# A change to a kernel

A Trainium2 kernel in raw Bass. Each change is traced through the code before it is run; then its result is given, and at the end why.

## The inputs

From the reference program:

~~~python
D_MODEL = 1024
BATCH = 1
SEQ = 1024
DEPTH = 1
DEC_BATCH = 8
DEC_SEQ = 1
PAST_LEN = 2048
PAGE_SIZE = 128
N_HEADS = 16
HEAD_DIM = 64
N_KV_HEADS = 4
GROUP = N_HEADS // N_KV_HEADS
ATTN_WIDTH = N_HEADS * HEAD_DIM
KV_WIDTH = N_KV_HEADS * HEAD_DIM
WINDOW = 128
ATTN_BLOCK = WINDOW
ATTN_SCALE = HEAD_DIM ** -0.5
NEG_BIG = -1e30
SGU_CHUNK = 128
SGU_WIDTH = D_MODEL
SGU_GROUPS = 8
SGU_GROUP_DIM = SGU_WIDTH // SGU_GROUPS
D_FF = 4 * D_MODEL
EPS = 1e-6
IN_SIZES = (SGU_WIDTH, SGU_WIDTH, ATTN_WIDTH, KV_WIDTH, KV_WIDTH, D_MODEL, D_MODEL)
IN_WIDTH = sum(IN_SIZES)
IN_OFFSETS = tuple(int(o) for o in np.cumsum(IN_SIZES)[:-1])
kernel_name = "hybrid_gated_sgu_swa_decoder_step"
_drawn_inputs = setup_inputs
def setup_inputs(seed: int = 0) -> dict:
    key = jax.random.key(seed)
    ks = jax.random.split(key, 20)
    nrm = lambda k, shape, scale: jax.random.normal(k, shape, jnp.float32) * scale
    gain = lambda k, shape: 1.0 + nrm(k, shape, 0.02)
    cache_shape = (DEPTH, DEC_BATCH, WINDOW, N_KV_HEADS, HEAD_DIM)
    return {
        "x_prompt": nrm(ks[0], (BATCH, SEQ, D_MODEL), 1.0),
        "x_sample": nrm(ks[1], (DEC_BATCH, DEC_SEQ, D_MODEL), 1.0),
        "cache_k_win": nrm(ks[2], cache_shape, 1.0),
        "cache_v_win": nrm(ks[3], cache_shape, 1.0),
        "ln1_g": gain(ks[4], (DEPTH, D_MODEL)),
        "w_in": nrm(ks[5], (DEPTH, D_MODEL, IN_WIDTH), D_MODEL ** -0.5),
        "sgu_norm_g": gain(ks[6], (DEPTH, SGU_WIDTH)),
        "sgu_w": nrm(ks[7], (DEPTH, SGU_GROUPS, SGU_CHUNK, SGU_CHUNK), 0.5 * SGU_CHUNK ** -0.5),
        "sgu_b": 1.0 + nrm(ks[8], (DEPTH, SGU_GROUPS, SGU_CHUNK), 0.1),
        "attn_sinks": nrm(ks[9], (DEPTH, N_HEADS), 1.0),
        "w_oa": nrm(ks[10], (DEPTH, SGU_WIDTH, D_MODEL), SGU_WIDTH ** -0.5),
        "w_ob": nrm(ks[11], (DEPTH, ATTN_WIDTH, D_MODEL), ATTN_WIDTH ** -0.5),
        "w_out": nrm(ks[12], (DEPTH, D_MODEL, D_MODEL), D_MODEL ** -0.5),
        "ln2_g": gain(ks[13], (DEPTH, D_MODEL)),
        "w_up": nrm(ks[14], (DEPTH, D_MODEL, D_FF), D_MODEL ** -0.5),
        "w_down": nrm(ks[15], (DEPTH, D_FF, D_MODEL), D_FF ** -0.5),
        "lnf_g": gain(ks[16], (D_MODEL,)),
    }
def setup_inputs(seed=0):
    import zlib
    import numpy as np
    out = dict(_drawn_inputs(seed))
    spreads = {}
    factors = {'ln1_g': 2.717, 'sgu_norm_g': 19.523, 'ln2_g': 3.099, 'lnf_g': 23.461, 'attn_sinks': 5.943}
    for name, (base, spread) in spreads.items():
        noise = np.random.default_rng([zlib.crc32(name.encode()), seed]).standard_normal(out[name].shape)
        drawn = base * np.exp(spread * noise) if base else spread * noise
        out[name] = __import__('jax').numpy.asarray(drawn.astype(out[name].dtype))
    for name, factor in factors.items():
        out[name] = (out[name] * factor).astype(out[name].dtype)
    return out
~~~

## The kernel

This version passes the check below. Parts that the changes do not touch are left out, as marked.

~~~python
from contextlib import ExitStack
import concourse.bass as bass
from concourse import mybir
from concourse.alu_op_type import AluOpType as ALU
F32 = mybir.dt.float32
F32R = mybir.dt.float32r
ACT = mybir.ActivationFunctionType
ds = bass.ds
class Chain:
    def __init__(self, eng, sem):
        self.eng, self.sem, self.n, self.local, self.outer = eng, sem, 0, 0, []
    def link(self, instruction):
# ... lines 13 to 19 left out
        before, per = self.outer.pop()
        assert self.local == per, self.local
        self.n, self.local = before + turns * per, 0
def build_trunk(nc, x_prompt, x_sample, cache_k, cache_v, ln1_g, w_in, sgu_norm_g, sgu_w, sgu_b,
                sinks, w_oa, w_ob, w_out, ln2_g, w_up, w_down, lnf_g,
                y_prompt, y_sample, k_win_p, v_win_p, k_win_s, v_win_s, sgu_v_s, x_keep, xn_keep, h_keep):
    P = 128
    SEQ, D = x_prompt.shape[1], x_prompt.shape[2]
    NB = x_sample.shape[0]
    T = SEQ + NB
    NT = 3
    TN = T // NT
    KT = D // P
    NBLK = SEQ // P
    NTOK = NBLK + 1
    W, NG, HD = cache_k.shape[2], cache_k.shape[3], cache_k.shape[4]
    H = sinks.shape[1]
# ... lines 37 to 41 left out
    ROWS = [P] * NBLK + [NB]
# ... lines 43 to 57 left out
    with ExitStack() as ctx:
# ... lines 59 to 73 left out
        xn_hi = place("xn_hi", [P, KT, T], F32R, r_0)
        xn_lo = place("xn_lo", [P, KT, T], F32R, r_0b)
# ... lines 76 to 78 left out
        x_stage = place("x_stage", [P, NTOK, D], F32, r_1)
# ... lines 80 to 96 left out
        xg = place("xg", [P, 3, KT, P], F32, r_2 + 4 * D)
# ... lines 98 to 100 left out
        x_t = place("x_t", [P, KT, T], F32, r_3)
# ... lines 102 to 119 left out
        HT = T // 2
        HN = HT // 2
        MH = KT // 2
        MW = MH * P
        wbuf = [place(f"wbuf{n}", [P, MH, MW], F32, at_) for n, at_ in enumerate(
            (r_3 + 8 * MH * HT + 4 * MH * MW + 4 * NB * HPG, r_3 + 8 * MH * HT, r_0b, r_0b + 4 * MH * MW, r_raw))]
        t_0 = place("t_0", [P, MH, HT], F32, r_0b + 8 * MH * MW)
        t_1 = place("t_1", [P, MH, HT], F32, r_0b + 8 * MH * MW + 4 * MH * HT)
        gv_row = place("gv_row", [P, D], F32, r_0b + 8 * MH * MW)
        bb = place("bb", [P, GS, P], F32, r_0b + 8 * MH * MW + 4 * D)
        vn = place("vn", [P, 2, D], F32, r_0b + 8 * MH * MW + 4 * MH * HT)
        wp_hi = place("wp_hi", [P, 2, MH, 2 * P], F32R, r_whi)
        wp_lo = place("wp_lo", [P, 2, MH, 2 * P], F32R, r_wlo)
        ident = sb("ident", [P, P])
        ones = sb("ones", [P, P])
        g1, g2 = sb("g1", [P, KT]), sb("g2", [P, KT])
        ssq, var, rstd = sb("ssq", [P, NTOK]), sb("var", [P, NTOK]), sb("rstd", [P, NTOK])
        mhalf = sb("mhalf", [P, NTOK])
        slopes, nsink = sb("slopes", [P, H]), sb("nsink", [P, H])
# ... lines 139 to 142 left out
        r_dec = region(4 * NB * H + 4 * NG * NB)
        q_dec = place("q_dec", [HD, NB, H], F32, r_dec)
        k_dec, v_dec = place("k_dec", [HD, NG, NB], F32, r_dec + 4 * NB * H), sb("v_dec", [HD, NG, NB])
        wt_dec = place("wt_dec", [NB, GS, NB], F32, r_dec)
        wt00 = place("wt00", [NB, GS], F32, r_dec + 4 * NB * H)
        r_s = region(4 * T + 8 * MH * HT)
# ... lines 149 to 158 left out
        sq_tmp = place("sq_tmp", [P, 2, HT], F32, r_s)
        rstd_b = place("rstd_b", [P, T], F32, r_s)
        xp_hi = [place(f"xp_hi{n}", [P, MH, HT], F32R, at_) for n, at_ in enumerate((r_3, r_s + 4 * T))]
        xp_lo = [place(f"xp_lo{n}", [P, MH, HT], F32R, at_ + 4 * MH * HT) for n, at_ in enumerate((r_3, r_s + 4 * T))]
        tmp = place("tmp", [P, D], F32, r_s + 4 * T)
# ... lines 164 to 169 stand in the diff
            return slice(t * P, t * P + ROWS[t])
        def sem(name):
            return ctx.enter_context(nc.semaphore(name))
        w_loaded = [sem("w_loaded0"), sem("w_loaded1")]
        w_hi_ready, w_split = sem("w_hi_ready"), sem("w_split")
        job_done = sem("job_done")
        bank_done, bank_hi, bank_free, gate_free = sem("bank_done"), sem("bank_hi"), sem("bank_free"), sem("gate_free")
        small_in, g1_in = sem("small_in"), sem("g1_in")
        const_ready = sem("const_ready")
# ... lines 179 to 185 stand in the diff
        scores_ready, scores_masked = sem("scores_ready"), sem("scores_masked")
        exp_done, rden_done, probs_ready, probs_turned = sem("exp_done"), sem("rden_done"), sem("probs_ready"), sem("probs_turned")
        pt_a, pt_v = sem("pt_a"), sem("pt_v")
        pv_done = sem("pv_done")
        o_moved = sem("o_moved")
# ... lines 191 to 200 left out
        xn_kept = [sem(f"xn_kept{n}") for n in range(3)]
# ... lines 202 to 211 left out
        xp_hi_ready, xp_split = sem("xp_hi_ready"), sem("xp_split")
# ... lines 213 to 259 left out
        def quarter(x, kh, th, n):
            return x[:, MH * kh + 2 * n:MH * kh + 2 * n + 2, th * HT:(th + 1) * HT]
# ... lines 262 to 279 left out
        def out_slot(x, i, p):
            mh, th = OUT_AT[i]
            return x[:, MH * mh + p, th * HT:(th + 1) * HT].rearrange("p (b t) -> p b t", b=2)
        def c_half(x, m):
            mh, th = C_ORDER[m // 2]
            return x[:, MH * mh + 2 * (m % 2):MH * mh + 2 * (m % 2) + 2, th * HT:(th + 1) * HT]
# ... lines 286 to 290 left out
        def keep_half(x, m):
            mh, th = C_ORDER[m // 2]
            row = (MH * mh + 2 * (m % 2)) * P
            return x[row:row + 2 * P, th * HT:(th + 1) * HT].rearrange("(k p) t -> p k t", p=P)
        @block.sync
        def _(sp):
# ... lines 297 to 306 stand in the diff
                    sp.dma_start(dst, src).then_inc(w_loaded[s], 16)
# ... lines 308 to 325 stand in the diff
                    sp.dma_start(dst[0, :, 0:W - 1].rearrange("b t g d -> b (t g d)"),
                                 src[0, :, 1:W].rearrange("b t g d -> b (t g d)")).then_inc(win_stored, 16)
            with sp.Fori(0, KT // 2) as i:
                for s in range(2):
                    load_block(i * 2 + JB + s, s, w_in, 0, i * 2 * P + s * P + OGB)
            def load_quarter(g, name):
# ... lines 332 to 334 left out
                row, col = row + kh * MH * P, col + mh * MW
                sp.dma_start(wbuf[roles(g)[name[:2]]][:, :, :],
                             w[row:row + MW, col:col + MW].rearrange("(k p) n -> p k n", p=P)).then_inc(wb_loads(g, name)[0], 16)
            def bring(g, x, kept, quarter_, landed):
                kh, th = quarter_
                if quarter_ == (1, 1):
                    sp.wait_ge(xp_split, 2 * 7 * (g + 1))
# ... lines 342 to 344 left out
                sp.dma_start(x[:, MH * kh:MH * kh + MH, cols],
                             kept[MH * P * kh:MH * P * (kh + 1), cols].rearrange("(k p) t -> p k t", p=P)).then_inc(landed[quarter_], 16)
# ... lines 347 to 352 left out
            sp.wait_ge(job_done, JW + 1)
            load_quarter(0, "21")
            load_quarter(0, "22")
            for g in range(NM):
                for w in range(14):
                    if g == G_OB and w in (9, 10, 11, 12):
                        bring(g, xn, xn_keep, ((1, 0), (0, 0), (0, 1), (1, 1))[w - 9], xn_in)
# ... lines 360 to 368 left out
                    if g == G_U and w == 0:
                        sp.wait_ge(vn_ready, NTOK)
                        sp.dma_start(sgu_v_s[0, :, 0, :], vn[0:NB, NBLK % 2, :]).then_inc(vs_stored, 16)
# ... lines 372 to 389 left out
                    if g == G_V and w == 10:
                        sp.wait_ge(xp_split, 2 * (7 * G_V + 6))
                        sp.dma_start(gv_row[:, :], sgu_norm_g.to_broadcast([P, D])).then_inc(gain_in, 16)
                        sp.dma_start(bb[:, :, :].rearrange("p g t -> p (g t)"),
                                     sgu_b.rearrange("a g t -> a (g t)").to_broadcast([P, GS * P])).then_inc(gain_in, 16)
            sp.wait_ge(xp_split, 2 * 7 * (NM - 1))
            sp.dma_start(gf_row[:, :], lnf_g.rearrange("(a n) -> a n", a=1).to_broadcast([P, D])).then_inc(gf_in, 16)
            for t in range(NTOK):
                sp.wait_ge(y_ready, t + 1)
                dst = y_prompt[0, t * P:(t + 1) * P, :] if t < NBLK else y_sample[:, 0, :]
                sp.dma_start(dst, y_t[0:ROWS[t], t % YS, :]).then_inc(y_stored[t % YS], 16)
            for s in range(YS):
                sp.wait_ge(y_stored[s], 16 * ((NTOK + YS - 1 - s) // YS))
# ... lines 403 to 406 left out
        def _(pool):
            chain = Chain(pool, chain_p)
            pool.sem_inc(w_split, 2)
            pool.sem_inc(job_done, 1)
            pool.sem_inc(bank_free, NT)
# ... lines 412 to 419 left out
            for t in range(NTOK):
                r = ROWS[t]
                pool.wait_ge(sq_done, t + 1)
                chain.link(nc.gpsimd.tensor_scalar(var[0:r, t:t + 1], ssq[0:r, t:t + 1], 1.0 / D, EPS,
                                                   ALU.mult, ALU.add))
                nc.gpsimd.tensor_tensor(rstd[0:r, t:t + 1], var[0:r, t:t + 1], mhalf[0:r, 0:1],
                                        ALU.pow).then_inc(rstd_done, 1)
# ... lines 427 to 432 stand in the diff
                nc.gpsimd.tensor_tensor(xg[:, t % 3, :, 0:r], x_t[:, :, toks(t)],
                                        g1[:, :].unsqueeze(2).to_broadcast([P, KT, r]), ALU.mult).then_inc(xg_done, 1)
            for h in range(H):
                nc.gpsimd.memset(slopes[:, h:h + 1], 2.0 ** (-8.0 * (h + 1) / H))
            nc.gpsimd.memset(ones[:, :], 1.0)
# ... lines 438 to 444 left out
            def unit(u, slot, b):
# ... lines 446 to 448 left out
                nc.gpsimd.tensor_tensor(p, p, rden[:, slot, :].unsqueeze(2).to_broadcast([P, HPG, 2 * P - lo]),
                                        ALU.mult).then_inc(probs_ready, 1)
            pool.wait_ge(nsink_ready, 1)
            def bias(g):
                nc.gpsimd.tensor_copy(nsink_g[:, :], nsink[:, g * HPG:(g + 1) * HPG])
                nc.gpsimd.tensor_tensor(
                    abias[:, :, :], dist8[:, :].unsqueeze(1).to_broadcast([P, HPG, 2 * P]),
                    slopes[:, g * HPG:(g + 1) * HPG].unsqueeze(2).to_broadcast([P, HPG, 2 * P]),
                    ALU.mult).then_inc(abias_ready, 1)
            bias(0)
            for u in range(NU):
                if u % NBLK == NBLK - 1 and u + 1 < NU:
                    pool.wait_ge(scores_masked, u + 1)
                    bias(u // NBLK + 1)
                unit(u, u % 2, u % NBLK)
# ... lines 464 to 539 left out
            for t in range(NTOK):
                r = ROWS[t]
                pool.wait_ge(y_sq, t + 1)
                chain.link(nc.gpsimd.tensor_scalar(var[0:r, t:t + 1], ssq[0:r, t:t + 1], 1.0, EPS, ALU.mult, ALU.add))
# ... lines 544 to 546 left out
        def _(act):
            def copy(dst, src):
                return nc.scalar.activation(dst, src, ACT.Copy)
            def copy_scaled(dst, src, scale):
                return nc.scalar.activation(dst, src, ACT.Copy, scale=scale)
            with nc.allow_non_contiguous_dma(reason="gains to partitions, 4 KB"):
# ... lines 553 to 555 left out
            def w_high(j):
                act.wait_ge(w_loaded[j % 2], j // 2 * 32 + 32)
                if j >= 2:
                    act.wait_ge(job_done, j)
                copy(w_hi[:, j % 2], raw[:, j % 2]).then_inc(w_hi_ready, 1)
            def high(t):
                r = ROWS[t]
# ... lines 563 to 581 stand in the diff
                cols = slice(b * TN, (b + 1) * TN)
                act.wait_ge(*((bank_done, 2 * j + b + 1) if b < 2 else (job_done, j + 2)))
                if j >= JB:
                    copy(gate_b[:, j - JB, cols], ps[:, b, 0:TN]).then_inc(bank_hi if n < NS else gate_free, 1)
                    return
                par, pair = j // 3 % 2, j % 3 - 1
                if pair < 0:
                    copy(kv_t[par][:, cols], ps[:, b, 0:TN])
                    for half in range(2):
                        last = copy(k_hi[par][half * HD:(half + 1) * HD, cols], ps[0:HD, b, 0:TN])
                else:
                    for half in range(2):
                        last = copy(q_st[par][0:HD, 2 * pair + half, cols], ps[half * HD:(half + 1) * HD, b, 0:TN])
                last.then_inc(bank_hi, 1)
            def exps(u):
                slot, lo = u % 2, P if u % NBLK == 0 else 0
# ... lines 598 to 603 left out
            def move_pt(u):
# ... lines 605 to 607 left out
                copy(p_t[:, 1, :, :], ps[:, 4 + 2 * (u % 2), :].rearrange("p (h q) -> p h q", h=HPG)).then_inc(pt_a, 1)
            def out(u):
                g, b = u // NBLK, u % NBLK
                act.wait_ge(pv_done, u + 1)
                copy(b_all[:, 2 * g:2 * g + 2, b * P:(b + 1) * P],
                     ps[:, 7, 0:2 * P].rearrange("p (t q) -> p t q", t=2)).then_inc(o_moved, 1)
            w_high(1)
            for n in range(3 * NT):
                if n == NT:
                    for slot in range(3):
                        act.wait_ge(xn_kept[slot], 3 * 16)
                bank_high(n)
                if n in (2, 5):
                    w_high(n // NT + 2)
            act.wait_ge(x_kept, 16)
# ... lines 623 to 643 left out
            for dst, src in ((ck, cache_k), (cv, cache_v)):
                act.dma_start(dst[:, :, :], src[0].rearrange("b w g d -> w b (g d)")).then_inc(cache_in, 16)
# ... lines 646 to 649 left out
            for b in range(NB):
# ... lines 651 to 653 left out
                copy(ck_t[:, b % 2, :, :], ps[0:HD, 6 + b % 2, :].rearrange("p (g w) -> p g w", g=NG)).then_inc(dk_moved, 1)
# ... lines 655 to 668 left out
            def w_high_piece(h):
                g, i, q = h // 14, h // 2 % 7, h % 2
                act.wait_ge(*((job_done, JW + h) if h < 2 else (prod_done, 2 * (h - 1))))
# ... lines 672 to 677 left out
                copy(wp_hi[:, h % 2], w_source(g, i, q)).then_inc(wp_hi_ready, 1)
            def x_high(n, half):
# ... lines 680 to 699 left out
                copy(xp_hi[n % 2][:, 2 * half:2 * half + 2, :], x_source(g, i, half)).then_inc(xp_hi_ready, 1)
# ... lines 701 to 729 left out
            def square(m):
                th = C_ORDER[m // 2][1]
                act.wait_ge(*c_moved(G_OUT, m))
                if m in (0, 4):
                    dst = sq_acc[:, :, th * HT:(th + 1) * HT]
                    act.wait_ge(xp_split, 2 * (7 * G_OUT + 6) + 1)
                else:
                    dst = sq_tmp[:, :, :]
                    act.wait_ge(sq_added, (1, 2, 3, 5, 6, 7).index(m))
                nc.scalar.activation(dst, c_half(res, m), ACT.Square).then_inc(sq_ready, 1)
            act.wait_ge(db_ready, 1)
            with nc.allow_non_contiguous_dma(reason="one number of each group"):
                act.dma_start(wt00[:, :], sgu_w[0, :, 0, 0:1].rearrange("g s -> s g").to_broadcast([NB, GS])).then_inc(gain_in, 16)
# ... lines 743 to 748 left out
            for h in range(HALVES):
# ... lines 750 to 763 left out
                if g == G_OB and w < KT:
# ... lines 765 to 768 left out
                if g == G_V and w == 13:
                    for t in range(NTOK):
                        r, bank = ROWS[t], 2 * (t % 2)
# ... lines 772 to 776 left out
                        nc.scalar.activation(vn[0:r, t % 2, :].rearrange("p (a b) -> p a b", a=2), ps[0:r, bank:bank + 2, :],
# ... lines 778 to 780 left out
            for t in range(NTOK):
                r, bank = ROWS[t], 2 * (t % 4)
# ... lines 783 to 785 left out
                nc.scalar.activation(y_junk[0:r, :, :], ps[0:r, bank:bank + 2, :], ACT.Square, scale=float(D) ** -0.5,
                                     accum_out=ssq[0:r, t:t + 1]).then_inc(y_sq, 1)
        @block.vector
        def _(dve):
            chain = Chain(dve, chain_v)
            tt, ts, cp = nc.vector.tensor_tensor, nc.vector.tensor_scalar, nc.vector.tensor_copy
# ... lines 792 to 807 stand in the diff
                dve.wait_ge(bank_hi, n + 1)
                if j >= JB:
                    dve.sem_inc(bank_free, 1)
                    return
                par, g, pair = j // 3 % 2, j // 3, j % 3 - 1
                dec = slice(TN - NB, TN)
                for half in range(2):
                    rows = slice(half * HD, (half + 1) * HD)
                    if pair < 0:
                        last = tt(k_lo[par][rows, cols], ps[0:HD, b, 0:TN], k_hi[par][rows, cols].bitcast(F32), ALU.subtract)
                    else:
                        h = 2 * pair + half
                        last = tt(q_st[par][HD:P, h, cols], ps[rows, b, 0:TN], q_st[par][0:HD, h, cols].bitcast(F32), ALU.subtract)
                        if b == NT - 1:
                            last = cp(q_dec[:, :, g * HPG + h], ps[rows, b, dec])
                if pair < 0 and b == NT - 1:
                    cp(k_dec[:, g, :], ps[0:HD, b, dec])
                    last = cp(v_dec[:, g, :], ps[HD:P, b, dec])
                last.then_inc(bank_free, 1)
            def mask(u):
                slot, lo = u % 2, P if u % NBLK == 0 else 0
# ... lines 829 to 831 left out
                if u % NBLK == 0:
                    dve.wait_ge(abias_ready, u // NBLK + 1)
                cp(prob[:, slot, :, 2 * P], nsink_g[:, :])
# ... lines 835 to 844 left out
            def move_pt(u):
# ... lines 846 to 848 left out
                if u % NBLK == 0:
                    dve.sem_inc(pt_v, 1)
                else:
                    cp(p_t[:, 0, :, :], ps[:, 3 + 2 * (u % 2), :].rearrange("p (h q) -> p h q", h=HPG)).then_inc(pt_v, 1)
            def move_v(g, n):
                dve.wait_ge(kv_turned, 3 * g + n + 1)
                if n == 1:
                    if g >= 1:
                        dve.wait_ge(tail_out, 64 * g)
                    cp(kv_tail[:, 0, :], ps[:, 7, 3 * P:4 * P]).then_inc(tail_ready, 1)
# ... lines 859 to 861 left out
            dve.wait_ge(small_in, 32)
            ts(nsink[:, :], nsink[:, :], -1.0, None, ALU.mult).then_inc(nsink_ready, 1)
# ... lines 864 to 867 left out
            for u in range(NU):
# ... lines 869 to 878 left out
                if b == 2:
                    dve.wait_ge(kv_turned, 3 * g + 3)
                    cp(kv_tail[0:NB, 1, :], ps[0:NB, 7, 0:P]).then_inc(tail_ready, 1)
# ... lines 882 to 897 left out
            tt(prod_t[:, :, :].rearrange("p b (g h) -> p b g h", g=NG), q_dec[:, :, :].rearrange("p b (g h) -> p b g h", g=NG),
               k_dec[:, :, :].rearrange("p g b -> p b g").unsqueeze(3).to_broadcast([HD, NB, NG, HPG]),
               ALU.mult).then_inc(dprod_ready, 1)
            split_lo(JB + 5, 1)
            dve.wait_ge(dst_done, NB)
            cp(st_sb[:, :], ps[:, 5, 0:P]).then_inc(dst_moved, 1)
# ... lines 904 to 911 left out
            ts(dself[:, :], ident[:, :], dprob[:, W:W + 1], None, ALU.mult).then_inc(dprobs, 1)
            split_lo(JB + 7, 1)
            dve.wait_ge(dp_turned, 1)
            cp(dp_t[:, :, :].rearrange("p b h -> p (b h)"), ps[:, 3, 0:P]).then_inc(dp_moved, 1)
# ... lines 916 to 927 left out
            def w_low_piece(h):
                g, i, q = h // 14, h // 2 % 7, h % 2
                dve.wait_ge(wp_hi_ready, h + 1)
                tt(wp_lo[:, h % 2], w_source(g, i, q), wp_hi[:, h % 2].bitcast(F32), ALU.subtract).then_inc(wp_split, 1)
            def x_low(n, half):
                two = slice(2 * half, 2 * half + 2)
                dve.wait_ge(xp_hi_ready, 2 * n + half + 1)
                tt(xp_lo[n % 2][:, two, :], x_source(n // 7, n % 7, half), xp_hi[n % 2][:, two, :].bitcast(F32),
                   ALU.subtract).then_inc(xp_split, 1)
            def out_dve(h):
# ... lines 938 to 940 left out
                for p in (2 * (h % 2), 2 * (h % 2) + 1):
# ... lines 942 to 948 left out
                    tt(slot, slot, banks(p), ALU.subtract if minus else ALU.add).then_inc(out_v, 1)
            def finish_up(g, m):
# ... lines 951 to 953 left out
                nc.vector.scalar_tensor_tensor(
                    out=c, in0=c, scalar=0.0, in1=rstd_b[:, th * HT:(th + 1) * HT].unsqueeze(1).to_broadcast([P, 2, HT]),
                    op0=ALU.max, op1=ALU.mult).then_inc(fin_v, 1)
            def finish_a(m):
                dve.wait_ge(*act_done(G_U, m))
                a_ = c_half(mix, m)
                tt(a_, a_, c_half(gate, m), ALU.mult).then_inc(fin_v, 1)
            def finish_ob(m):
                mh, n = C_ORDER[m // 2][0], m % 2
                dve.wait_ge(*c_moved(G_OB, m))
                dve.wait_ge(gate_ready, MH * mh + 2 * n + 2)
                c = c_half(gate, m)
                tt(c, c, c_half(gate_b, m), ALU.mult).then_inc(fin_v, 1)
            def finish_oa(m):
# ... lines 968 to 970 left out
                tt(c, c, c_half(gate, m), ALU.mult).then_inc(fin_v, 1)
            def blocks(g, n):
                return [[quarter(x_of[g], kh, th, n) for th in range(2)] for kh in range(2)]
            def x_sum1(g, n):
                b = blocks(g, n)
                if g == G_OB:
                    dve.wait_ge(job_done, JW + 1)
# ... lines 978 to 980 left out
                elif g == G_U:
                    dve.wait_ge(mix_ready, NTOK)
# ... lines 983 to 986 left out
                tt(x_source(g, 5, n), b[0][0], b[0][1], ALU.subtract).then_inc(t_added, 1)
            def x_sum2(g, n):
# ... lines 989 to 991 left out
                elif g == G_U:
                    dve.wait_ge(vs_stored, 16)
                    dve.wait_ge(mixed, NTOK)
                dve.wait_ge(t_added, t_count(g, 1 + n))
                nc.vector.scalar_tensor_tensor(out=x_source(g, 2, n), in0=b[1][1], scalar=-1.0, in1=x_source(g, 5, n),
                                               op0=ALU.mult, op1=ALU.subtract).then_inc(t_added, 1)
            def x_sum3(g, n):
                b = blocks(g, n)
                tt(x_source(g, 3, n), b[1][1], b[0][1], ALU.subtract).then_inc(t_added, 1)
            def x_sum4(g, n):
                b = blocks(g, n)
                nc.vector.scalar_tensor_tensor(out=x_source(g, 4, n), in0=x_source(g, 2, n), scalar=-1.0, in1=b[1][0],
                                               op0=ALU.mult, op1=ALU.subtract).then_inc(t_added, 1)
# ... lines 1005 to 1029 left out
            cp(wt[:, :, :], ps[:, 6:8, :].rearrange("p a (g q) -> p (a g) q", q=P)).then_inc(wt_ready, 1)
            w_low_piece(0)
            def scale_v(t):
                r, bank = ROWS[t], 2 * (t % 2)
                dve.wait_ge(v_rstd, t + 1)
                dve.wait_ge(v_sq, t + 1)
                nc.vector.scalar_tensor_tensor(
                    out=vn[0:r, t % 2, :].rearrange("p (a b) -> p a b", a=2), in0=ps[0:r, bank:bank + 2, :],
                    scalar=rstd[0:r, t:t + 1], in1=gv_row[0:r, :].rearrange("p (a b) -> p a b", a=2),
                    op0=ALU.mult, op1=ALU.mult).then_inc(vn_ready, 1)
            def move_mixed(t):
                r, bank = ROWS[t], 4 + 2 * (t % 2)
# ... lines 1042 to 1045 left out
            for h in range(HALVES):
# ... lines 1047 to 1051 left out
                if (g, w) == (G_UP, 3):
                    for n, (bank, t0, t1) in enumerate(RB):
                        dve.wait_ge(rb_ready, n + 1)
                        w_ = min(t1 * P, T) - t0 * P
                        cp(rstd_b[:, t0 * P:t0 * P + w_], ps[:, bank, 0:w_]).then_inc(rb_moved, 1)
# ... lines 1057 to 1070 left out
                for e, m in finished(g, w):
                    if e == G_U:
                        if m == 0:
                            dve.wait_ge(mix_ready, NTOK)
# ... lines 1075 to 1079 left out
                if (g, w) == (G_V, 13):
                    out_dve(h)
                    dve.wait_ge(gain_in, 3 * 16)
                    for t in range(NTOK):
                        if t < 2:
                            scale_v(t)
                    for t in range(NTOK):
                        move_mixed(t)
                        if t + 2 < NTOK:
# ... lines 1089 to 1091 left out
            for t in range(NTOK):
                r, bank = ROWS[t], 2 * (t % 4)
# ... lines 1094 to 1096 left out
                nc.vector.scalar_tensor_tensor(
                    out=y_t[0:r, t % YS, :].rearrange("p (a b) -> p a b", a=2), in0=ps[0:r, bank:bank + 2, :],
                    scalar=rstd[0:r, t:t + 1], in1=gf_row[0:r, :].rearrange("p (a b) -> p a b", a=2),
                    op0=ALU.mult, op1=ALU.mult).then_inc(y_ready, 1)
        @block.tensor
        def _(pe):
# ... lines 1103 to 1120 stand in the diff
            pe.wait_ge(const_ready, 1)
            def spread(t):
                pe.wait_ge(rstd_done, t + 1)
                if t >= 2:
# ... lines 1125 to 1144 stand in the diff
                    pe.wait_ge(bank_free, n0 + NT + 6 + ((b + 1) * P - 1) // TN + 1)
                pe.wait_ge(pt_a, u + 1)
                pe.wait_ge(pt_v, u + 1)
                keys = slice((b - 1) * P + lo, (b + 1) * P)
                for h in range(HPG):
                    c = (h % 2) * 2 * P
                    for n, k_ in enumerate((k_hi[par], k_lo[par])):
# ... lines 1152 to 1154 left out
            def turn_probs(u, b):
                pe.wait_ge(probs_ready, u + 1)
                for kb in range(1 if b == 0 else 0, 2):
                    for h in range(HPG):
                        last = turn(ps[:, 3 + 2 * (b % 2) + kb, h * P:(h + 1) * P], prob[:, b % 2, h, kb * P:(kb + 1) * P])
                last.then_inc(probs_turned, 1)
            def values(u, par, b):
                pe.wait_ge(pt_a, u + 3)
                pe.wait_ge(pt_v, u + 3)
                pe.wait_ge(o_moved, u + 1)
                first = 1 if b == 0 else 0
                for kb in range(first, 2):
                    for odd in range(2):
                        last = mm(ps[odd * HD:(odd + 1) * HD, 7, 0:2 * P], v_dup[par][:, b - 1 + kb, :],
# ... lines 1169 to 1175 stand in the diff
                for par in range(2):
                    g, u0 = gp * 2 + par, gp * 2 * NBLK + par * NBLK
                    n0 = gp * 6 * NT + par * 3 * NT
                    def next_bank(m):
                        bank(gp * 6 + 3 * par + 3 + m // NT, n0 + 3 * NT + m, (par + 1 + m // NT) % 2, m % NT)
                    scores(u0, n0, par, 0)
                    next_bank(0)
                    for b in range(NBLK):
                        if b + 1 < NBLK:
                            scores(u0 + b + 1, n0, par, b + 1)
                        if b < 2:
                            pe.wait_ge(o_moved, u0 + b + 1)
                            for t in range(4):
                                last = turn(ps[:, 7, t * P:(t + 1) * P], kv_t[par][:, (4 * b + t) * P:(4 * b + t + 1) * P])
                            last.then_inc(kv_turned, 1)
                        if b == 2:
                            pe.wait_ge(o_moved, u0 + b + 1)
                            turn(ps[0:NB, 7, 0:P], kv_t[par][:, SEQ:T]).then_inc(kv_turned, 1)
# ... lines 1194 to 1200 left out
            def gate_bank(m):
                if m < NT:
                    pe.wait_ge(bank_free, NS + m + 1)
                else:
                    pe.wait_ge(gate_free, m - NT + 1)
                n = NS + m
                bank(n // NT, None, n // NT % 2, n % NT)
# ... lines 1208 to 1211 left out
            for b in range(NB + 1):
                if b < NB:
                    if b >= 2:
                        pe.wait_ge(dk_moved, b - 1)
                    for g in range(NG):
                        last = turn(ps[0:HD, 6 + b % 2, g * P:(g + 1) * P], ck[:, b, g * HD:(g + 1) * HD])
# ... lines 1218 to 1246 left out
            for m in range(10, 15):
                gate_bank(m)
                if m == 12:
                    pe.wait_ge(sgu_masked, 1)
                    pe.wait_ge(db_ready, 1)
                    for g in range(GS):
                        last = turn(ps[:, 6 + g // 4, (g % 4) * P:(g % 4 + 1) * P], sgu_raw[:, g, :])
                    last.then_inc(wt_turned, 1)
            pe.wait_ge(gate_free, 15)
            def sums(bank):
                pe.wait_ge(sq_added, 6)
                pe.wait_ge(sq_ready, 8)
                for t in range(NTOK):
                    for row in range(2):
                        last = mm(ps[0:ROWS[t], bank, t:t + 1], sq_acc[:, row, toks(t)], ones[:, 0:1],
                                  start=(row == 0), stop=(row == 1))
                return last
            def turn_v(t):
                r, bank = ROWS[t], 2 * (t % 2)
                pe.wait_ge(*act_done(G_V, 3 if t < 4 else 7))
                pe.wait_ge(*(moved(G_V, 6, t) if t < 2 else (vn_ready, t - 1)))
                for k in range(KT):
                    last = turn(ps[0:r, bank + k // 4, (k % 4) * P:(k % 4 + 1) * P], mix[:, k, toks(t)])
                last.then_inc(vt_turned, 1)
            def mix_v(t):
                r, bank = ROWS[t], 4 + 2 * (t % 2)
                pe.wait_ge(vn_ready, t + 1)
                pe.wait_ge(*(moved(G_V, 6, 2 + t) if t < 2 else (mix_ready, t - 1)))
                for g in range(GS):
                    w_ = wt[:, g, :] if t < NBLK else wt_dec[:, g, :]
                    last = mm(ps[:, bank + g // 4, (g % 4) * P:(g % 4) * P + r], vn[0:r, t % 2, g * P:(g + 1) * P], w_,
                              start=True, stop=True)
                last.then_inc(mixed, 1)
            def product(g, i, p):
# ... lines 1281 to 1283 left out
                if n > 0:
                    pe.wait_ge(*(moved(g, i - 1, p) if i > 0 else moved(g - 1, 6, p)))
                if n == 0 and p == 2:
                    pe.wait_ge(wt_ready, 1)
                if n == 7 * G_U:
# ... lines 1289 to 1299 stand in the diff
                last.then_inc(prod_done, 1)
            def turn_y(t):
                r, bank = ROWS[t], 2 * (t % 4)
                if t < 4:
                    pe.wait_ge(*moved(NM - 1, 6, t))
# ... lines 1305 to 1307 left out
                for k in range(KT):
                    last = turn(ps[0:r, bank + k // 4, (k % 4) * P:(k % 4 + 1) * P], res[:, k, toks(t)])
                last.then_inc(y_turned, 1)
            for n in range(7 * NM):
                for p in range(4):
# ... lines 1313 to 1320 left out
                    if n == 7 * G_V + 6 and p == 3:
                        turn_v(1)
                        for t in range(NTOK):
                            mix_v(t)
                            if t + 2 < NTOK:
# ... lines 1326 to 1329 left out
                    if n == 7 * G_UP + 1 and p == 1:
                        pe.wait_ge(rs_ready, 1)
                        for m, (bank, t0, t1) in enumerate(RB):
                            if m >= 2:
                                pe.wait_ge(rb_moved, m - 1)
                            for t in range(t0, t1):
                                last = spread_rstd(ps[:, bank, (t - t0) * P:(t - t0) * P + ROWS[t]], t)
                            last.then_inc(rb_ready, 1)
            for t in range(2, NTOK):
                turn_y(t)
_INS = ["x_prompt", "x_sample", "cache_k_win", "cache_v_win", "ln1_g", "w_in", "sgu_norm_g", "sgu_w", "sgu_b",
        "attn_sinks", "w_oa", "w_ob", "w_out", "ln2_g", "w_up", "w_down", "lnf_g"]
# ... lines 1342 to 1362 left out
~~~

## The check

Each version is built for the chip and then run in the instruction-level simulator with its race detector on. The run must end, and the outputs must be finite and agree with the reference within bounds. A version can fail by a data race, a semaphore race, a deadlock, NaN or inf, wrong values, a read of memory that it has not written, or a refusal by the build. The simulator fills memory that was never written with NaN and refuses most reads of bytes that still belong to an earlier tile.

## Change 1, to the kernel above

~~~diff
--- before.py
+++ after.py
@@ -164,6 +164,10 @@
         ps = ctx.enter_context(nc.psum_tensor("ps", [P, 8, 512], F32))
         def pset(s, rows=slice(0, P)):
             return ps[rows, 3 * s:3 * s + 3, 0:TN]
+        KA = 5
+        def turned(t):
+            first = 2 + 2 * (t % 2)
+            return ps[:, first:first + 2, :].rearrange("p a (k q) -> p (a k) q", q=P)
         def by3(ap):
             return ap.rearrange("p (b t) -> p b t", b=NT)
         def toks(t):
@@ -179,7 +183,7 @@
         chain_a, chain_v, chain_p = sem("chain_a"), sem("chain_v"), sem("chain_p")
         x_in = [sem(f"x_in{t}") for t in range(NTOK)]
         sq_done, rstd_done, rstd_spread = sem("sq_done"), sem("rstd_done"), sem("rstd_spread")
-        xt_done, xt_moved, x_kept = sem("xt_done"), sem("xt_moved"), sem("x_kept")
+        xt_done, xt_moved, xt_moved_v, x_kept = (sem(n) for n in ("xt_done", "xt_moved", "xt_moved_v", "x_kept"))
         xg_done, xn_ready, xhi_done, xn_done = sem("xg_done"), sem("xn_ready"), sem("xhi_done"), sem("xn_done")
         abias_ready = sem("abias_ready")
         kv_turned, v_moved, tail_ready, tail_out = sem("kv_turned"), sem("v_moved"), sem("tail_ready"), sem("tail_out")
@@ -297,10 +301,6 @@
             for t in range(NBLK):
                 sp.dma_start(x_stage[:, t, :], x_prompt[0, t * P:(t + 1) * P, :]).then_inc(x_in[t], 16)
             sp.dma_start(x_stage[0:NB, NBLK, :], x_sample[:, 0, :]).then_inc(x_in[NBLK], 16)
-            with nc.allow_non_contiguous_dma(reason="gains to partitions, 4 KB each"):
-                for dst, src in ((g2, ln2_g[0]),):
-                    sp.dma_start(dst[:, :], src.rearrange("(k p) -> p k", p=P)).then_inc(small_in, 16)
-            sp.dma_start(nsink[:, :], sinks.to_broadcast([P, H])).then_inc(small_in, 16)
             def load(j, s, two):
                 sp.wait_ge(w_split, j + 1)
                 for dst, src in two:
@@ -308,18 +308,25 @@
             def load_block(j, s, w, row, col):
                 halves = w[ds(row, D), ds(col, P)].rearrange("(two k p) n -> two p k n", two=2, p=P)
                 load(j, s, [(raw[:, s, h * KT // 2:(h + 1) * KT // 2, :], halves[h]) for h in (1, 0)])
+            def keep_xn(t):
+                sp.wait_ge(xn_ready, t + 1)
+                sp.dma_start(xn_keep[:, toks(t)].rearrange("(k p) t -> p k t", p=P),
+                             xg[:, t % 3, :, 0:ROWS[t]]).then_inc(xn_kept[t % 3], 16)
             for g in range(NG):
                 j, s = 3 * g, g % 2
                 load(j, s, [(raw[:, s, :, half * HD:(half + 1) * HD],
                              w_in[:, g * HD + col:(g + 1) * HD + col].rearrange("(k p) n -> p k n", p=P))
                             for half, col in ((0, OK), (1, OVA))])
+                if g == 0:
+                    for t in range(3):
+                        keep_xn(t)
                 load_block(j + 1, 1 - s, w_in, 0, g * 2 * P + OQ)
                 if g == 0:
-                    for t in range(NTOK):
-                        r = ROWS[t]
-                        sp.wait_ge(xn_ready, t + 1)
-                        sp.dma_start(xn_keep[:, toks(t)].rearrange("(k p) t -> p k t", p=P),
-                                     xg[:, t % 3, :, 0:r]).then_inc(xn_kept[t % 3], 16)
+                    with nc.allow_non_contiguous_dma(reason="gains to partitions, 4 KB"):
+                        sp.dma_start(g2[:, :], ln2_g[0].rearrange("(k p) -> p k", p=P)).then_inc(small_in, 16)
+                    sp.dma_start(nsink[:, :], sinks.to_broadcast([P, H])).then_inc(small_in, 16)
+                    for t in range(3, NTOK):
+                        keep_xn(t)
                 load_block(j + 2, s, w_in, 0, g * 2 * P + P + OQ)
                 if g in (1, 2):
                     dst, src = ((k_win_s, cache_k), (v_win_s, cache_v))[g - 1]
@@ -427,6 +434,7 @@
                 if t == 0:
                     pool.wait_ge(g1_in, 16)
                 pool.wait_ge(xt_moved, t + 1)
+                pool.wait_ge(xt_moved_v, t + 1)
                 if t >= 3:
                     pool.wait_ge(xn_done, t - 2)
                     pool.wait_ge(xn_kept[t % 3], 16 * (t // 3))
@@ -563,19 +571,21 @@
                 act.wait_ge(xn_ready, t + 1)
                 copy(xn_hi[:, :, toks(t)], xg[:, t % 3, :, 0:r]).then_inc(xhi_done, 1)
             for t in range(NTOK):
-                r, first = ROWS[t], 2 * (t % 3)
+                r = ROWS[t]
                 act.wait_ge(x_in[t], 16)
                 if t >= 1:
                     act.wait_ge(sq_done, t)
                 nc.scalar.activation(tmp[0:r, :], x_stage[0:r, t, :], ACT.Square,
                                      accum_out=ssq[0:r, t:t + 1]).then_inc(sq_done, 1)
                 act.wait_ge(xt_done, t + 1)
-                copy(x_t[:, :, toks(t)], ps[:, first:first + 2, :].rearrange("p a (k q) -> p (a k) q", q=P)[:, :, 0:r]).then_inc(xt_moved, 1)
-                if t >= 1:
-                    high(t - 1)
-                if t == NBLK - 3:
+                copy(x_t[:, 0:KA, toks(t)], turned(t)[:, 0:KA, 0:r]).then_inc(xt_moved, 1)
+                if t >= 2:
+                    high(t - 2)
+                if t == 4:
                     w_high(0)
+            high(NTOK - 2)
             high(NTOK - 1)
+            act.wait_ge(xt_moved_v, NTOK)
             act.dma_start(x_keep.rearrange("(k p) t -> p k t", p=P), x_t[:, :, :]).then_inc(x_kept, 16)
             def bank_high(n):
                 j, b = n // NT, n % NT
@@ -792,16 +802,28 @@
             def split_lo(j, s):
                 dve.wait_ge(w_hi_ready, j + 1)
                 tt(w_lo[:, s], raw[:, s], w_hi[:, s].bitcast(F32), ALU.subtract).then_inc(w_split, 1)
-            for t in range(NTOK):
-                r = ROWS[t]
+            def copy_xt(t):
+                dve.wait_ge(xt_done, t + 1)
+                cp(x_t[:, KA:KT, toks(t)], turned(t)[:, KA:KT, 0:ROWS[t]]).then_inc(xt_moved_v, 1)
+            def scale_x(t):
                 dve.wait_ge(xg_done, t + 1)
                 dve.wait_ge(rstd_spread, t + 1)
-                x_ = xg[:, t % 3, :, 0:r]
-                tt(x_, x_, ps[:, 6 + t % 2, 0:r].unsqueeze(1).to_broadcast([P, KT, r]), ALU.mult).then_inc(xn_ready, 1)
+                x_ = xg[:, t % 3, :, 0:ROWS[t]]
+                tt(x_, x_, ps[:, 6 + t % 2, 0:ROWS[t]].unsqueeze(1).to_broadcast([P, KT, ROWS[t]]), ALU.mult).then_inc(xn_ready, 1)
+            def low(t):
                 dve.wait_ge(xhi_done, t + 1)
-                tt(xn_lo[:, :, toks(t)], x_, xn_hi[:, :, toks(t)].bitcast(F32), ALU.subtract).then_inc(xn_done, 1)
-                if t == NBLK - 4:
+                tt(xn_lo[:, :, toks(t)], xg[:, t % 3, :, 0:ROWS[t]], xn_hi[:, :, toks(t)].bitcast(F32), ALU.subtract).then_inc(xn_done, 1)
+            for t in range(NTOK):
+                copy_xt(t)
+                if t >= 1:
+                    scale_x(t - 1)
+                if t >= 2:
+                    low(t - 2)
+                if t == 4:
                     split_lo(0, 0)
+            scale_x(NTOK - 1)
+            low(NTOK - 2)
+            low(NTOK - 1)
             def bank_low(n):
                 j, b = n // NT, n % NT
                 cols = slice(b * TN, (b + 1) * TN)
@@ -1103,18 +1125,19 @@
             mm = nc.tensor.matmul
             def turn(out, in_, r=P):
                 return nc.tensor.transpose(out, in_, ident[0:r, 0:r])
-            def bank(j, n, s, b, ready=None):
+            def bank(j, n, s, b, ready=None, ks=range(KT)):
                 if b == 0:
                     pe.wait_ge(w_split, j + 3)
                 if ready is not None:
                     pe.wait_ge(xn_done, ready)
                 if n is not None:
                     pe.wait_ge(bank_free, n + 1)
-                for k in range(KT):
+                for k in ks:
                     for p, (w, x) in enumerate(((w_hi, xn_hi), (w_hi, xn_lo), (w_lo, xn_hi))):
                         last = mm(ps[:, b, 0:TN], w[:, s, k, :], x[:, k, b * TN:(b + 1) * TN],
                                   start=(k == 0 and p == 0), stop=(k == KT - 1 and p == 2))
-                last.then_inc(bank_done if b < NT - 1 else job_done, 1)
+                if k == KT - 1:
+                    last.then_inc(bank_done if b < NT - 1 else job_done, 1)
             def spread_rstd(place_, t):
                 r = ROWS[t]
                 return mm(place_, rstd[0:r, t:t + 1].to_broadcast([r, P]), ident[0:r, 0:r], start=True, stop=True)
@@ -1125,20 +1148,24 @@
                     pe.wait_ge(xn_ready, t - 1)
                 spread_rstd(ps[:, 6 + t % 2, 0:ROWS[t]], t).then_inc(rstd_spread, 1)
             for t in range(NTOK):
-                r, first = ROWS[t], 2 * (t % 3)
+                r = ROWS[t]
                 pe.wait_ge(x_in[t], 16)
-                if t >= 3:
-                    spread(t - 3)
-                    pe.wait_ge(xt_moved, t - 2)
+                if t >= 2:
+                    pe.wait_ge(xt_moved, t - 1)
+                    pe.wait_ge(xt_moved_v, t - 1)
                 for k in range(KT):
-                    last = turn(ps[:, first + k // 4, (k % 4) * P:(k % 4) * P + r], x_stage[0:r, t, k * P:(k + 1) * P], r)
+                    last = turn(turned(t)[:, k, 0:r], x_stage[0:r, t, k * P:(k + 1) * P], r)
                 last.then_inc(xt_done, 1)
-            spread(NTOK - 3)
-            pe.wait_ge(xt_moved, NTOK - 2)
-            bank(0, 0, 0, 0, ready=3)
+                if t >= 2:
+                    spread(t - 2)
+                if t >= 7:
+                    bank(0, 0, 0, 0, ready=3, ks=range((t - 7) * KT // 2, (t - 6) * KT // 2))
             spread(NTOK - 2)
+            bank(0, 1, 0, 1, ready=6, ks=range(KT // 2))
             spread(NTOK - 1)
+            bank(0, 1, 0, 1, ks=range(KT // 2, KT))
             pe.wait_ge(xt_moved, NTOK)
+            pe.wait_ge(xt_moved_v, NTOK)
             def scores(u, n0, par, b):
                 lo, slot = P if b == 0 else 0, b % 2
                 if b in (0, 2, 5):
@@ -1169,7 +1196,7 @@
                                   p_t[:, kb, :, :].rearrange("p (t r) q -> p r t q", r=2)[:, odd],
                                   start=(kb == first), stop=(kb == 1))
                 last.then_inc(pv_done, 1)
-            for n in range(1, 3 * NT):
+            for n in range(2, 3 * NT):
                 b = n % NT
                 bank(n // NT, n, n // NT % 2, b, ready=min(NTOK, -(-(b + 1) * TN // P)))
             with pe.Fori(0, NG // 2) as gp:
@@ -1289,11 +1316,11 @@
                     pe.wait_ge(*((vn_ready, NTOK) if p < 2 else (mix_ready, NTOK)))
                 passes = ((wp_hi, xp_hi), (wp_hi, xp_lo), (wp_lo, xp_hi))
                 first = i in (0, 1, 5)
-                for k in range(MH):
-                    if p == 0 and k % 2 == 0:
-                        pe.wait_ge(xp_split, 2 * n + k // 2 + 1)
-                    for m, (w, x) in enumerate(passes):
-                        for b in range(2):
+                for b in range(2):
+                    for k in range(MH):
+                        if p == 0 and b == 0 and k % 2 == 0:
+                            pe.wait_ge(xp_split, 2 * n + k // 2 + 1)
+                        for m, (w, x) in enumerate(passes):
                             last = mm(ps[:, 2 * p + b, 0:HN], w[:, (2 * n + p // 2) % 2, k, p % 2 * P:(p % 2 + 1) * P],
                                       x[n % 2][:, k, b * HN:(b + 1) * HN], start=(first and k == 0 and m == 0),
                                       stop=(k == MH - 1 and m == 2), skip_group_check=not first)
~~~

### Trace

1. The diff, hunk by hunk.
- Adds `KA = 5` and `turned(t)`: PSUM banks 2,3 for even t and 4,5 for odd t, viewed as 8 blocks of 128 columns.
- Adds semaphore `xt_moved_v`.
- SP: the `g2` and `nsink` loads (`small_in`) move after `load_block(1)`. `keep_xn(0..2)` now precedes that load, and 3..8 follow it.
- Pool: also waits `xt_moved_v`.
- ACT: copies only blocks 0..4 to `x_t`, runs `high` two tokens late, and calls `w_high(0)` at t == 4.
- DVE: `copy_xt` takes blocks 5..7; `scale_x` is one token late, `low` two.
- PE `bank`: gains `ks`, with the increment only at k == 7.
- PE prologue: two-deep transposes with bank(0,0) and bank(0,1) cut in halves; the later loop starts at 2.
- `product`: the b loop moves outermost.

Sizes: T = 1032, TN = 344, NT = 3, KT = 8, NTOK = 9.

2. SP order. `load(0)` waits `w_split` 1 and `load_block(1)` waits 2; Pool's `pool.sem_inc(w_split, 2)` meets both. `keep_xn(2)` waits `xn_ready` 3, which needs only weight-free work. `load(2)` waits `w_split` 3, from `split_lo(0, 0)`. `small_in` still totals 32, and DVE's `wait_ge(small_in, 32)` needs both DMAs. Each `xn_kept` slot gets three DMAs, 48, as ACT's `3 * 16` expects. The unseen readers of `g2` cannot be checked here.

3. Could the prologue deadlock?
- PE trip 0 transposes without a move wait; trip 2 waits both move counts at 1, transposes, then does spread(0).
- DVE trip 1 does copy_xt(1), then scale_x(0), which needs spread(0) and xg(0). Spread(0) needs copies of token 0 and `rstd_done` 1, all earlier. From PE, ACT trip 1 needs only `xt_done` 2.
- Middle, t = 4: DVE scale_x(3) needs spread(3) from PE trip 5, which waits moves 4 (copies 0..3) and `xn_ready` 2. Both are met. Pool's xg(3) waits `xn_done` 1 and `xn_kept[0]` 16, from low(0) and keep_xn(0). DVE low(2) waits `xhi_done` 3 from ACT trip 4. `split_lo` then waits `w_high(0)` in that same ACT trip.
- No wait in these trips points forward into its own chain.

4. Last trips. PE trip 7 does spread(5), then k 0..3 of bank(0,0): `w_split` 3, `xn_done` 3, `bank_free` 1. Trip 8 does spread(6) and k 4..7. Then spread(7) waits `xn_ready` 6; bank(0,1) waits `xn_done` 6, from DVE trip 7; spread(8) waits `xn_ready` 7 and `rstd_done` 9. DVE's scale_x(7), low(6), scale_x(8), low(7), low(8) match ACT's high(6), high(7), high(8). The chain drains.

5. Are the split accumulations sound? `start` fires only at k == 0 and `stop` only at k == 7, so bank 0 has one clear and 24 matmuls over trips 7 and 8. In between, transposes write banks 2..5 and spreads write 6,7. The PSUM page of the Trainium skill says `first_mm` clears only the output's own bank, so the partial sums survive. Tokens 0..2 cover columns 0..343 and tokens 0..5 cover up to 687, so `ready=3` and `ready=6` suffice. `bank_done` gets 1 then 2. Bank n = 2 reuses physical bank 2 only after both move counts reach 9.

6. Buffer reuse. xg(t) overwrites slot t-3 after `xn_done` t-2 and the keep DMA, which covers low, high and the store. Bank 6+t%2 is rewritten after `xn_ready` t-1. The `x_keep` DMA waits `xt_moved_v` 9. For ACT's own part, `high(8)` waits `xn_ready` 9, and Pool waits `xt_moved` 9 on the way to that, so both parts of `x_t` have landed.

7. `product` with b outermost: p == 0, b == 0 waits at k = 0 and k = 2 cover b == 1 and later p. Each bank keeps its own k order and its own single start; `prod_done` follows the last matmul. The sums are unchanged.

8. The two movers of one transposed token. ACT:
`act.wait_ge(xt_done, t + 1)` then `copy(x_t[:, 0:KA, toks(t)], turned(t)[:, 0:KA, 0:r])`.
DVE:
`dve.wait_ge(xt_done, t + 1)` then `cp(x_t[:, KA:KT, toks(t)], turned(t)[:, KA:KT, 0:ROWS[t]])`.
A bank holds 512 fp32 columns, four blocks. For t = 0, blocks 0..3 lie in bank 2 and 4..7 in bank 3. With KA = 5 ACT reads bank 2 and block 4 in bank 3, columns 0..127, while DVE reads bank 3, columns 128..511, all on 128 partitions. Do they share a bank? Yes: bank 3 for even t, bank 5 for odd t.

9. Does anything order the two reads? DVE's wait is `xt_done` alone; it has no wait on `xt_moved` before `cp`. ACT has no wait on `xt_moved_v` until after its loop. ACT does its square before the `xt_done` wait, but that is no order: at t = 0 both can be parked on `xt_done` 1 and start on the same increment. PE's waits on both moves at t+2 order only the next write. So the pair is unordered in every trip.

10. Does read against read count? The byte ranges are disjoint and neither writes PSUM, so it is no ordinary overlap race. The PSUM page of the Trainium skill, however, states that ScalarE and VectorE reads of one bank and quadrant at once raise the collision error, disjoint columns included, and that colliding readers mostly get wrong data. Bank 3 is shared on all four quadrants. The split at 5 rather than 4 makes the conflict. The kernel's `move_pt`, by contrast, gives ACT and DVE different banks (4 + 2*(u%2) and 3 + 2*(u%2)).

11. Operand legality. `cp` reads fp32 PSUM and writes fp32 SBUF on VectorE, and its columns 0:r were written by the transpose, including r = 8 for t = 8. Nothing unwritten is read.

12. Weighing. Ordering, counts, accumulation and reuse close on printed lines. The one thing left open is the unordered ACT and DVE reading of the second bank of each pair, met first at token 0. The forecast is a PSUM bank conflict; the remaining doubt is whether the detector counts two reads.

Verdict before the run: it fails with a data race (chance of passing: 42 in 100).

### Result

The version failed with a data race.

~~~text
PsumBankConflict: PSUM bank conflict (core 0): Activation READ(ps) and the earlier DVE READ(ps) both use PSUM bank 3, partitions 0-31, and nothing orders them: the earlier instruction is DVE instruction #1 and engine Activation is only synchronized with DVE instructions through #0.
Prior Instruction I-3378 : DVE TensorCopy wait:S[xt_done]>=1 out=[dt.float32@x_t_75_set+5160:[[8256, 128], [1032, 3], [1, 128]]] in=[dt.float32@ps_set+1664:[[4096, 128], [1, 384]]]  update:S[xt_moved_v]++1
Current Instruction I-1006 : ACT Activation wait:S[xt_done]>=1 out=[dt.float32@x_t_75_set:[[8256, 128], [1032, 5], [1, 128]]] in=[dt.float32@ps_set+1024:[[4096, 128], [1, 640]], 0, 1, 0] func=ActivationFunctionType.Copy  update:S[xt_moved]++1
~~~

## Trying a fix

Steps 8 to 10 found it: with `KA = 5`, DVE #1 reads ps+1664 and Activation reads from ps+1024 for 640 columns, so both use bank 3. A repair must end each engine's share at the bank edge, block 4; that keeps both movers unordered and parallel.

~~~diff
--- before.py
+++ after.py
@@ -165,5 +165,5 @@
         def pset(s, rows=slice(0, P)):
             return ps[rows, 3 * s:3 * s + 3, 0:TN]
-        KA = 5
+        KA = 4
         def turned(t):
             first = 2 + 2 * (t % 2)
~~~

With four blocks each, ACT reads only banks 2 and 4 and DVE only banks 3 and 5, so even copies of neighbouring tokens never share a bank. Both slices follow `KA`, so `x_t` stays fully covered and every count is unchanged. What remains is a fault that the early stop hid, in the halved banks, the later loads or the reordered `product`. Their waits close on the printed lines, so a pass is likely. Chance of passing: 89 in 100.

The patched version passed the check.

The run confirms that moving the split from 5 to 4 removes the conflict and that the check finds no further fault; the patched version was not run on a chip. The patch cures the fault and gives up only ACT's fifth block, which DVE now copies. "A repair must end each engine's share at the bank edge" is too strong: a wait that puts one copy after the other would also order the reads, at the cost of their overlap. "Their waits close on the printed lines" is also too strong: the `g2` load moved, and the readers of `g2` stand in left-out lines, so for them only the run speaks.

## Why change 1 failed

The deciding rule is that two engines may not access one PSUM bank in the same quadrant at once, reads against reads and disjoint columns included. The message applies it, and the PSUM page of the Trainium skill states it.

Before the change ACT alone copied the transposed blocks to `x_t`, so no second reader existed.

On a chip, reads of the shared bank that overlap would raise the collision error and mostly return wrong data.

The trace in hindsight. Steps 8 to 10 decided it, and they hold. Step 12 left one doubt, "whether the detector counts two reads"; the message settles that it does. The orderings closed in steps 2 to 7 are consistent with the pass of the patched version, which alters only `KA`. Step 2 leaves the readers of `g2` open, as left-out lines, and says so; step 12 is therefore wrong to call the two reads "The one thing left open".

To carry over. When a PSUM evacuation is divided by columns between ScalarE and VectorE, convert the split index to fp32 columns and check that it falls on a 512-column bank boundary, or that a wait orders the two reads; unordered reads of disjoint columns of one bank in the same quadrant still conflict.
